# Feed-forward RMS-norm scale reworked: mean square, root, reciprocal and broadcast carried as three 192-token rows instead of token columns

A Trainium2 kernel in raw Bass, reviewed for correctness before it was run.

## The reference

~~~python
import jax, jax.numpy as jnp
from jax import lax
import numpy as np
D_MODEL = 1024
BATCH = 1
SEQ = 512
DEPTH = 2
DEC_BATCH = 1
DEC_SEQ = 64
PAST_LEN = 256
CHUNK = 64
EPS = 1e-6
ROPE_THETA = 10000.0
D_FF = 2816
NEG = -1e30
MLP_CHUNK = 128
A_GROUPS = 4
A_GDIM = 64
A_WIDTH = A_GROUPS * A_GDIM
B_HEADS = 8
B_KV_HEADS = 2
B_HEAD_DIM = 64
B_GROUP = B_HEADS // B_KV_HEADS
B_Q = B_HEADS * B_HEAD_DIM
B_KV = B_KV_HEADS * B_HEAD_DIM
WINDOW = 128
C_HEADS = 4
C_Q_LORA = 384
C_KV_LORA = 128
C_NOPE = 64
C_ROPE = 32
C_V = 64
MLA_Q_BLOCK = 128
SPLIT_SIZES = (A_WIDTH, A_WIDTH, B_Q, B_KV, B_KV, C_Q_LORA, C_KV_LORA, C_ROPE)
D_IN = sum(SPLIT_SIZES)
D_MIX = A_WIDTH + B_Q + C_HEADS * C_V
kernel_name = "hymba_chunk_stream_encoder_step"
def rmsnorm(x, g):
    xf = x.astype(jnp.float32)
    y = xf * lax.rsqrt(jnp.mean(xf * xf, axis=-1, keepdims=True) + EPS)
    return (y * g.astype(jnp.float32)).astype(x.dtype)
def rope(x, pos):
    d = x.shape[-1]
    half = d // 2
    inv = ROPE_THETA ** (-2.0 * jnp.arange(half, dtype=jnp.float32) / d)
    ang = pos.astype(jnp.float32)[:, None] * inv[None, :]
    cos = jnp.cos(ang)[:, None, :]
    sin = jnp.sin(ang)[:, None, :]
    xf = x.astype(jnp.float32)
    x1, x2 = xf[..., :half], xf[..., half:]
    return jnp.concatenate([x1 * cos - x2 * sin, x2 * cos + x1 * sin], axis=-1).astype(x.dtype)
def ffn_half(x, g, wg, wu, wd):
    h = rmsnorm(x, g)
    return x + 0.5 * ((jax.nn.silu(h @ wg) * (h @ wu)) @ wd)
def split_proj(z):
    offs = [int(o) for o in np.cumsum(SPLIT_SIZES)[:-1]]
    return jnp.split(z, offs, axis=-1)
def chunk_mask(n):
    i = jnp.arange(n)
    return (i[None, :] // CHUNK) <= (i[:, None] // CHUNK)
def chunk_mlp_prompt(u, v, ws, bs):
    B, S, _ = v.shape
    n = S // MLP_CHUNK
    w = jnp.where(chunk_mask(MLP_CHUNK)[None], ws, 0.0).astype(v.dtype)
    vb = v.reshape(B, n, MLP_CHUNK, A_GROUPS, A_GDIM)
    mixed = jnp.einsum('gij,bnjgc->bnigc', w, vb) + bs.T[None, None, :, :, None]
    return u * mixed.reshape(B, S, A_WIDTH)
def chunk_mlp_sample(u, v, ws, bs):
    B, T, _ = v.shape
    w = jnp.where(chunk_mask(T)[None], ws[:, :T, :T], 0.0).astype(v.dtype)
    vb = v.reshape(B, T, A_GROUPS, A_GDIM)
    mixed = jnp.einsum('gij,bjgc->bigc', w, vb) + bs[:, :T].T[None, :, :, None]
    return u * mixed.reshape(B, T, A_WIDTH)
def attend_sinks(q, k, v, sink, valid):
    s = jnp.einsum('...qhgd,...khd->...hgqk', q, k).astype(jnp.float32) * (B_HEAD_DIM ** -0.5)
    if valid is not None:
        s = jnp.where(valid, s, NEG)
    sk = sink.astype(jnp.float32).reshape(B_KV_HEADS, B_GROUP)[:, :, None, None]
    m = jnp.maximum(jnp.max(s, axis=-1, keepdims=True), sk)
    p = jnp.exp(s - m)
    den = jnp.sum(p, axis=-1, keepdims=True) + jnp.exp(sk - m)
    return jnp.einsum('...hgqk,...khd->...qhgd', (p / den).astype(v.dtype), v)
def swa_prompt(q, k, v, sink):
    B, S = q.shape[:2]
    n = S // CHUNK
    wc = WINDOW // CHUNK
    qb = q.reshape(B, n, CHUNK, B_KV_HEADS, B_GROUP, B_HEAD_DIM)
    pad = ((0, 0), (wc * CHUNK, 0), (0, 0), (0, 0))
    kp = jnp.pad(k, pad).reshape(B, n + wc, CHUNK, B_KV_HEADS, B_HEAD_DIM)
    vp = jnp.pad(v, pad).reshape(B, n + wc, CHUNK, B_KV_HEADS, B_HEAD_DIM)
    kb = jnp.concatenate([kp[:, j:j + n] for j in range(wc + 1)], axis=2)
    vb = jnp.concatenate([vp[:, j:j + n] for j in range(wc + 1)], axis=2)
    kpos = (jnp.arange(n)[:, None] - wc) * CHUNK + jnp.arange((wc + 1) * CHUNK)[None, :]
    valid = (kpos >= 0)[None, :, None, None, None, :]
    o = attend_sinks(qb, kb, vb, sink, valid)
    return o.reshape(B, S, B_Q)
def swa_sample(q, k, v, ck, cv, sink):
    B, T = q.shape[:2]
    qb = q.reshape(B, T, B_KV_HEADS, B_GROUP, B_HEAD_DIM)
    kk = jnp.concatenate([ck, k], axis=1)
    vv = jnp.concatenate([cv, v], axis=1)
    return attend_sinks(qb, kk, vv, sink, None).reshape(B, T, B_Q)
def mla_attend(q_lat, q_pe, ckv, kpe, mask):
    s = (jnp.einsum('...qhr,...kr->...hqk', q_lat, ckv)
         + jnp.einsum('...qhp,...kp->...hqk', q_pe, kpe)).astype(jnp.float32) * ((C_NOPE + C_ROPE) ** -0.5)
    if mask is not None:
        s = jnp.where(mask, s, NEG)
    p = jax.nn.softmax(s, axis=-1).astype(ckv.dtype)
    return jnp.einsum('...hqk,...kr->...qhr', p, ckv)
def mla_prompt(q_lat, q_pe, ckv, kpe):
    B, S, H, R = q_lat.shape
    nb = S // MLA_Q_BLOCK
    kchunk = jnp.arange(S) // CHUNK
    def blk(args):
        i, ql, qp = args
        qchunk = (i * MLA_Q_BLOCK + jnp.arange(MLA_Q_BLOCK)) // CHUNK
        mask = (kchunk[None, :] <= qchunk[:, None])[None, None]
        return mla_attend(ql, qp, ckv, kpe, mask)
    def to_blocks(t):
        return jnp.swapaxes(t.reshape((B, nb, MLA_Q_BLOCK) + t.shape[2:]), 0, 1)
    o = lax.map(blk, (jnp.arange(nb), to_blocks(q_lat), to_blocks(q_pe)))
    return jnp.swapaxes(o, 0, 1).reshape(B, S, H, R)
def token_mix(z, pos, ws, bs, sink, g_q, w_uq, w_uk, w_uv, g_kv, cache):
    B, T = z.shape[:2]
    u, va, q, k, vb, cq, ckv_raw, kpe_raw = split_proj(z)
    q = rope(q.reshape(B, T, B_HEADS, B_HEAD_DIM), pos)
    k = rope(k.reshape(B, T, B_KV_HEADS, B_HEAD_DIM), pos)
    vb = vb.reshape(B, T, B_KV_HEADS, B_HEAD_DIM)
    qc = (rmsnorm(cq, g_q) @ w_uq).reshape(B, T, C_HEADS, C_NOPE + C_ROPE)
    q_nope, q_pe = qc[..., :C_NOPE], rope(qc[..., C_NOPE:], pos)
    q_lat = jnp.einsum('bthn,hrn->bthr', q_nope, w_uk)
    ckv = rmsnorm(ckv_raw, g_kv)
    kpe = rope(kpe_raw[:, :, None, :], pos)[:, :, 0, :]
    if cache is None:
        a = chunk_mlp_prompt(u, va, ws, bs)
        b = swa_prompt(q, k, vb, sink)
        c_lat = mla_prompt(q_lat, q_pe, ckv, kpe)
        w = min(WINDOW, T)
        state = (k[:, T - w:], vb[:, T - w:], ckv, kpe)
    else:
        ck, cv, cckv, ckpe = cache
        a = chunk_mlp_sample(u, va, ws, bs)
        b = swa_sample(q, k, vb, ck, cv, sink)
        c_lat = mla_attend(q_lat, q_pe, jnp.concatenate([cckv, ckv], axis=1),
                           jnp.concatenate([ckpe, kpe], axis=1), None)
        state = (k, vb, ckv, kpe, va)
    c = jnp.einsum('bthr,hrv->bthv', c_lat, w_uv).reshape(B, T, C_HEADS * C_V)
    return jnp.concatenate([a, b, c], axis=-1), state
def layer(h, pos, cache, n1, w1g, w1u, w1d, nm, w_in, ws, bs, sink, g_q, w_uq, w_uk, w_uv, g_kv,
          w_out, n2, w2g, w2u, w2d):
    h = ffn_half(h, n1, w1g, w1u, w1d)
    z = rmsnorm(h, nm) @ w_in
    m, st = token_mix(z, pos, ws, bs, sink, g_q, w_uq, w_uk, w_uv, g_kv, cache)
    h = h + m @ w_out
    h = ffn_half(h, n2, w2g, w2u, w2d)
    return h, st
def setup_inputs(seed: int = 0) -> dict:
    key = jax.random.key(seed)
    ks = iter(jax.random.split(key, 32))
    def nrm(shape, scale):
        return jax.random.normal(next(ks), shape, jnp.float32) * scale
    def gain(shape):
        return 1.0 + nrm(shape, 0.02)
    swa_c = min(WINDOW, PAST_LEN)
    return {
        "x_prompt": nrm((BATCH, SEQ, D_MODEL), 1.0),
        "x_sample": nrm((DEC_BATCH, DEC_SEQ, D_MODEL), 1.0),
        "cache_swa_k": nrm((DEPTH, DEC_BATCH, swa_c, B_KV_HEADS, B_HEAD_DIM), 1.0),
        "cache_swa_v": nrm((DEPTH, DEC_BATCH, swa_c, B_KV_HEADS, B_HEAD_DIM), 1.0),
        "cache_mla_ckv": nrm((DEPTH, DEC_BATCH, PAST_LEN, C_KV_LORA), 1.0),
        "cache_mla_kpe": nrm((DEPTH, DEC_BATCH, PAST_LEN, C_ROPE), 1.0),
        "norm_ffn1": gain((DEPTH, D_MODEL)),
        "w1_gate": nrm((DEPTH, D_MODEL, D_FF), D_MODEL ** -0.5),
        "w1_up": nrm((DEPTH, D_MODEL, D_FF), D_MODEL ** -0.5),
        "w1_down": nrm((DEPTH, D_FF, D_MODEL), D_FF ** -0.5),
        "norm_mix": gain((DEPTH, D_MODEL)),
        "w_in": nrm((DEPTH, D_MODEL, D_IN), D_MODEL ** -0.5),
        "cm_w_s": nrm((DEPTH, A_GROUPS, MLP_CHUNK, MLP_CHUNK), MLP_CHUNK ** -0.5),
        "cm_b": 1.0 + nrm((DEPTH, A_GROUPS, MLP_CHUNK), 0.1),
        "swa_sink": nrm((DEPTH, B_HEADS), 0.5),
        "mla_norm_q": gain((DEPTH, C_Q_LORA)),
        "mla_w_uq": nrm((DEPTH, C_Q_LORA, C_HEADS * (C_NOPE + C_ROPE)), C_Q_LORA ** -0.5),
        "mla_w_uk": nrm((DEPTH, C_HEADS, C_KV_LORA, C_NOPE), C_KV_LORA ** -0.5),
        "mla_w_uv": nrm((DEPTH, C_HEADS, C_KV_LORA, C_V), C_KV_LORA ** -0.5),
        "mla_norm_kv": gain((DEPTH, C_KV_LORA)),
        "w_out": nrm((DEPTH, D_MIX, D_MODEL), D_MIX ** -0.5),
        "norm_ffn2": gain((DEPTH, D_MODEL)),
        "w2_gate": nrm((DEPTH, D_MODEL, D_FF), D_MODEL ** -0.5),
        "w2_up": nrm((DEPTH, D_MODEL, D_FF), D_MODEL ** -0.5),
        "w2_down": nrm((DEPTH, D_FF, D_MODEL), D_FF ** -0.5),
        "norm_final": gain((D_MODEL,)),
    }
def reference(x_prompt, x_sample, cache_swa_k, cache_swa_v, cache_mla_ckv, cache_mla_kpe,
              norm_ffn1, w1_gate, w1_up, w1_down, norm_mix, w_in, cm_w_s, cm_b, swa_sink,
              mla_norm_q, mla_w_uq, mla_w_uk, mla_w_uv, mla_norm_kv, w_out,
              norm_ffn2, w2_gate, w2_up, w2_down, norm_final):
    S = x_prompt.shape[1]
    T = x_sample.shape[1]
    past = cache_mla_ckv.shape[2]
    pos_p = jnp.arange(S, dtype=jnp.int32)
    pos_s = past + jnp.arange(T, dtype=jnp.int32)
    hp, hs = x_prompt, x_sample
    st_p, st_s = [], []
    for l in range(DEPTH):
        wts = (norm_ffn1[l], w1_gate[l], w1_up[l], w1_down[l], norm_mix[l], w_in[l],
               cm_w_s[l], cm_b[l], swa_sink[l], mla_norm_q[l], mla_w_uq[l], mla_w_uk[l],
               mla_w_uv[l], mla_norm_kv[l], w_out[l], norm_ffn2[l], w2_gate[l], w2_up[l], w2_down[l])
        hp, sp = layer(hp, pos_p, None, *wts)
        hs, ss = layer(hs, pos_s, (cache_swa_k[l], cache_swa_v[l], cache_mla_ckv[l], cache_mla_kpe[l]), *wts)
        st_p.append(sp)
        st_s.append(ss)
    y_prompt = rmsnorm(hp, norm_final)
    y_sample = rmsnorm(hs, norm_final)
    swa_k_prompt = jnp.stack([s[0] for s in st_p])
    swa_v_prompt = jnp.stack([s[1] for s in st_p])
    mla_ckv_prompt = jnp.stack([s[2] for s in st_p])
    mla_kpe_prompt = jnp.stack([s[3] for s in st_p])
    swa_k_sample = jnp.stack([s[0] for s in st_s])
    swa_v_sample = jnp.stack([s[1] for s in st_s])
    mla_ckv_sample = jnp.stack([s[2] for s in st_s])
    mla_kpe_sample = jnp.stack([s[3] for s in st_s])
    chunkmlp_v_sample = jnp.stack([s[4] for s in st_s])
    return (y_prompt, y_sample, swa_k_prompt, swa_v_prompt, mla_ckv_prompt, mla_kpe_prompt,
            swa_k_sample, swa_v_sample, mla_ckv_sample, mla_kpe_sample, chunkmlp_v_sample)
_drawn_inputs = setup_inputs
def setup_inputs(seed=0):
    import zlib
    import numpy as np
    out = dict(_drawn_inputs(seed))
    spreads = {}
    factors = {'norm_ffn1': 4.591,
     'swa_sink': 64.0,
     'mla_norm_q': 8.0,
     'mla_norm_kv': 2.875,
     'norm_ffn2': 5.832,
     'norm_final': 7.832,
     'cache_swa_k': 4.142,
     'cache_swa_v': 3.46,
     'cache_mla_ckv': 6.667,
     'cache_mla_kpe': 8.0,
     'cm_b': 4.206}
    for name, (base, spread) in spreads.items():
        noise = np.random.default_rng([zlib.crc32(name.encode()), seed]).standard_normal(out[name].shape)
        drawn = base * np.exp(spread * noise) if base else spread * noise
        out[name] = __import__('jax').numpy.asarray(drawn.astype(out[name].dtype))
    for name, factor in factors.items():
        out[name] = (out[name] * factor).astype(out[name].dtype)
    return out
~~~

## The kernel before

This version passed the check below.

Parts that the change does not touch are left out, as marked.

~~~python
from contextlib import ExitStack
import concourse.bass as bass
import numpy as np
from concourse import mybir
F32 = mybir.dt.float32
F32R = mybir.dt.float32r
ACT = mybir.ActivationFunctionType
ALU = mybir.AluOpType
AX_X = mybir.AxisListType.X
P = 128
D_MODEL, D_FF, DEPTH = 1024, 2816, 2
SEQ, DEC = 512, 64
NT = SEQ + DEC
HALF = NT // 2
KD = D_MODEL // P
KF = D_FF // P
CHUNK = 64
EPS = 1e-6
A_WIDTH, A_GROUPS, A_GDIM = 256, 4, 64
B_HEADS, B_KV_HEADS, B_DIM = 8, 2, 64
B_GROUP = B_HEADS // B_KV_HEADS
C_HEADS, C_Q, C_KV, C_NOPE, C_ROPE, C_V = 4, 384, 128, 64, 32, 64
KQ = C_Q // P
WINDOW, PAST = 128, 256
B_SCALE = float(B_DIM) ** -0.5
C_SCALE = float(C_NOPE + C_ROPE) ** -0.5
NEG = -1e30
COL_U, COL_VA, COL_Q, COL_K = 0, 256, 512, 1024
COL_V, COL_CQ, COL_CKV, COL_KPE = 1152, 1280, 1664, 1792
ROW_B, ROW_C = A_WIDTH, A_WIDTH + B_HEADS * B_DIM
TILES = [(t * P, min(P, NT - t * P)) for t in range(5)]
RAW, RING = 2, 4
SLOT = 8 * P
WIN = ["k", "v", "q0", "q1", "q2", "q3", "va0", "va1", "u0", "u1", "ckv", "cq0", "cq1", "cq2", "kpe", "qn"]
DOWN_SLOTS = 2 * KD
F1D = 0
ZIN = F1D + DOWN_SLOTS
AB = ZIN + len(WIN)
CC = AB + 6
F2D = CC + 2
SLOTS = F2D + DOWN_SLOTS
assert all(x % RING == 0 for x in (F1D, ZIN, AB, F2D, SLOTS))
MP = KF // 2
SETS = 2 * MP
KP = KD // 2
PHASE = 7 * SETS
A11, A12, S1, S2, S3, S4, A22 = range(7)
B11, B21, B22, T1, T2, T3, T4 = range(7)
ALONE, FIRST, SECOND, THIRD = range(4)
DOWN_ORDER = [16, 17, 18, 19] + list(range(7)) + [20, 21, 15]
DOWN_K = 7
NP = len(DOWN_ORDER)
BLOCK_K = 7
EVEN_K, ODD_K = slice(BLOCK_K, BLOCK_K + KD, 2), slice(BLOCK_K + 1, BLOCK_K + KD, 2)
DOWN_PAIR = [0, 1, 3, 2, 2, 2, 2, 3]
H_PARTS = 8
# ... lines 57 to 66 left out
PRODUCTS = {A11: (B11, ALONE, None), A12: (B21, FIRST, 0), S1: (T1, SECOND, 0), S2: (T2, FIRST, 1),
            S3: (T3, SECOND, 1), S4: (B22, THIRD, 0), A22: (T4, THIRD, 1)}
C11, C12, C21, C22, U2, U4, U3, P1 = range(8)
def is_plain(layer, w):
    return w == 1 or layer == 0
def plain_before(layer, w):
    return layer + w
def set_number(layer, w, i, b):
    return layer * (2 * SETS) + (w * SETS + b) + 2 * i
def slot_dmas(s):
# ... lines 77 to 89 left out
RAW_PER_LAYER = [sum(slot_dmas(s) for s in range(SLOTS) if s % RAW == r) for r in range(RAW)]
# ... lines 91 to 93 left out
MSLOTS = WIN + ["A0", "A1", "B0", "B1", "B2", "B3", "C0", "C1"]
UNITS = 2 * len(TILES)
MLA_TILES = [1, 3, 4, 2, 0]
PLAN = """z:k@0 w:q0 sumx@1 w:q1 sw:k z:v@2 w:q2 rot:k z:q0@0 tw@2 z:q1@1 w:q3 sw:q1 rot:q1 w:va0 tc@2 w:va1 sw:q0
# ... lines 98 to 105 left out
MIX = [t.partition("@")[0] for t in PLAN]
PAIRS = {t.partition("@")[0]: int(t.partition("@")[2]) for t in PLAN if "@" in t}
SWAPPED = ("k", "q0", "q1", "q2", "q3")
# ... lines 109 to 149 left out
SLOT_STEPS = {ZIN + n: [f"z:{z}"] for n, z in enumerate(WIN)}
# ... lines 151 to 154 left out
SLOT_STARTS = {min(steps, key=MIX.index): s for s, steps in SLOT_STEPS.items()}
SLOT_ENDS = {max(steps, key=MIX.index): s for s, steps in SLOT_STEPS.items()}
# ... lines 157 to 160 left out
PE_STEPS = [s for s in MIX if s not in SLOT_ENDS and s in PAIRS]
SCORES = [s for s in MIX if split(s)[0] in ("S", "MS")]
EXPS = [s for s in MIX if split(s)[0] in ("E", "ME")]
TURNS = [s for s in MIX if split(s)[0] in ("T", "MT")]
VALUES = [s.replace("T:", "O:") for s in TURNS]
# ... lines 166 to 176 left out
ACT_STEPS = [x for s in MIX for x in scalar_ops(s)]
DVE_STEPS = [x for s in MIX for x in vector_ops(s)]
# ... lines 179 to 237 left out
AHEAD = [1, 2]
G_FFN1, G_MIX, G_FFN2, G_Q, G_KV = 0, 24, 40, 56, 62
N_GAINS = 64
def build(nc, a, outs):
    ctx = ExitStack()
    with ctx:
        def at(name, shape, dtype, offset):
            return nc.alloc_sbuf_tensor_at(name, shape, dtype, offset=offset)
        def sb(name, shape, dtype=F32):
            return ctx.enter_context(nc.sbuf_tensor(name, shape, dtype))
        U = NT * 4
        ACT_BYTES, X_BYTES, TEMP_BYTES = 2 * KF * U, 2 * KD * U, 2 * U
        RING_BYTES = RING * SLOT * 4
# ... lines 251 to 291 left out
        UNIT = 7 * HALF * 4
# ... lines 293 to 356 left out
        KEYS = PAST + NT
# ... lines 358 to 371 left out
        ps = [ctx.enter_context(nc.psum_tensor(f"pair{p}", [P, 2, 512], F32)) for p in range(4)]
        def halves(p):
            return ps[p][:, :, 0:HALF]
        def two(t):
            return t.rearrange("p (a n) -> p a n", a=2)
        def flat(p):
            return ps[p][:, :, :].rearrange("p a n -> p (a n)")
        def sem(name):
            return ctx.enter_context(nc.semaphore(name))
# ... lines 381 to 396 left out
        b12_high, b12_ready = sem("b12_high"), sem("b12_ready")
        t_even, t_odd, t_sum = sem("t_even"), sem("t_odd"), sem("t_sum")
        t_high = [sem(f"t_high{n}") for n in range(4)]
        t_ready = [sem(f"t_ready{n}") for n in range(7)]
        fh_ready, f_ready = sem("hidden_high_ready"), sem("hidden_ready")
        c_part_done = sem("c_part_done")
        cleared = sem("sq_sum_cleared")
        pe_step, act_step, dve_step = sem("pe_step"), sem("act_step"), sem("dve_step")
        sign_made = sem("sign_made")
        swap_in = [sem(f"swap_in{j}") for j in range(2)]
        mix_in, table_in, mix_stored = sem("mix_in"), sem("table_in"), sem("mix_stored")
        y_done, y_stored, y_scale = sem("y_done"), sem("y_stored"), sem("y_scale")
        spread_made, rms_spread, scale_made = sem("spread_made"), sem("rms_spread"), sem("scale_made")
        parts_kept = sem("parts_kept")
        y_ready, out_scaled = sem("y_ready"), sem("out_scaled")
        y_left, y_right = sem("y_left"), sem("y_right")
        down_in = sem("down_in")
        d_high, d_sum, d_used = sem("down_chunk_high"), sem("down_chunk_sum"), sem("down_chunk_used")
        d_low = sem("down_chunk_low")
        d_left, d_out, d_scaled, h_part = sem("down_left"), sem("down_out"), sem("down_scaled"), sem("h_part")
        dt_sum, dt_high, dt_ready = sem("down_t_sum"), sem("down_t_high"), sem("down_t_ready")
        h_by_act, plain_low = sem("h_by_act"), sem("plain_low")
        def stand_alone(eng):
            eng.sem_inc(waits_passed, 1)
        def slot_done(eng, layer, s, ahead=0):
            eng.wait_ge(slot_used, layer * SLOTS + ahead + (RING + s + 1))
        def pe_did(eng, layer, name):
            if name in SLOT_ENDS:
                slot_done(eng, layer, SLOT_ENDS[name])
            else:
                eng.wait_ge(pe_step, layer * len(PE_STEPS) + (PE_STEPS.index(name) + 1))
        def act_did(eng, layer, name):
            eng.wait_ge(act_step, layer * len(ACT_STEPS) + (ACT_STEPS.index(name) + 1))
        def dve_did(eng, layer, name):
            eng.wait_ge(dve_step, layer * len(DVE_STEPS) + (DVE_STEPS.index(name) + 1))
        def updates(layer, phase):
            return KD + layer * (3 * KD) + KD * phase
        MIX_IN_FIRST = 16 * 17
        N_MIX_IN = MIX_IN_FIRST + 16 * 3
        N_STORES = 9
        block = ctx.enter_context(nc.Block())
        @block.sync
        def _(sp):
            sp.dma_start(ident[:, :], a["const"][0]).then_inc(ident_in, 16)
            sp.dma_start(x_tok[0:DEC, 4, :], a["x_sample"][0]).then_inc(x_sample_in, 16)
            for row, name in ((0, "norm_ffn1"), (G_MIX, "norm_mix"), (G_FFN2, "norm_ffn2"),
# ... lines 443 to 445 left out
            sp.dma_start(g_rows[2 * KD:3 * KD, :], a["norm_final"].rearrange("(m p) -> m p", p=P)).then_inc(gain_rows_in, 16)
            sp.dma_start(mean_d[:, :], a["const"][3]).then_inc(consts_in, 16)
            sp.dma_start(rot64[:, :], a["const"][1]).then_inc(consts_in, 16)
            sp.dma_start(rep32[:, :], a["const"][4, 0:C_ROPE]).then_inc(consts_in, 16)
# ... lines 450 to 624 left out
        def _(pool):
# ... lines 626 to 636 left out
            def plain_lows(layer, w, b):
                q = set_number(layer, w, 0, b)
                for n in range(2):
# ... lines 640 to 643 left out
                    if b == 1:
                        pool.wait_ge(plain_low, 3 * plain_before(layer, w) + n + 2)
                        pool.wait_ge(low_by_pool, 2 * q + n)
                        pool.sem_inc(low_by_pool, 1)
# ... lines 648 to 666 left out
        def _(act):
            def high(layer, s, ahead=0):
                act.wait_ge(raw_loaded[s % RAW], raw_goal(layer, s, ahead))
                act.wait_ge(slot_used, layer * SLOTS + ahead + (s + 1))
                n = slot_size(s % SLOTS)
                nc.scalar.activation(wh[s % RING][:, 0:n], raw[s % RAW][:, raw_from(s):raw_from(s) + n], ACT.Copy).then_inc(high_ready, 1)
            def gain_at(col):
                return gains[:, col:col + 1] if isinstance(col, int) else gains[:, bass.ds(col, 1)]
            def square(m, count):
                act.wait_ge(h_ready, count + (m + 1))
                nc.scalar.activation(squares[m][:, :], h[:, m, :], ACT.Square).then_inc(sq_made, 1)
            def square_in_turn(m, count, added):
                act.wait_ge(h_ready, count + (m + 1))
                act.wait_ge(sq_added, added + (m + 1))
                stand_alone(act)
                nc.scalar.activation(sq_tmp[:, :], h[:, m, :], ACT.Square).then_inc(sq_made, 1)
            def absorb(m, count, gain_col):
                act.wait_ge(h_ready, count + (m + 1))
                nc.scalar.activation(xh[:, m, :], h[:, m, :], ACT.Copy, scale=gain_at(gain_col + m)).then_inc(xh_ready, 1)
            def even(ph, p, count, gain_col):
                act.wait_ge(h_ready, count + (2 * p + 1))
                nc.scalar.activation(tf[p // 2][:, seat(p), 1, B11, :], h[:, 2 * p, 0:HALF], ACT.Copy, scale=gain_at(gain_col + 2 * p)).then_inc(t_even, 1)
                act.wait_ge(t_even, ph * KP + (p + 1))
                nc.scalar.activation(tr[p // 2][:, seat(p), 0, B11, :], tf[p // 2][:, seat(p), 1, B11, :], ACT.Copy).then_inc(t_high[0], 1)
            def even_combined(ph, p):
                act.wait_ge(t_sum, ph * (4 * KP) + (4 * p + 1))
                nc.scalar.activation(tr[p // 2][:, seat(p), 0, T1, :], tf[p // 2][:, seat(p), 1, T1, :], ACT.Copy).then_inc(t_high[2], 1)
            def odd(ph, p, count, gain_col):
                act.wait_ge(h_ready, count + (2 * p + 2))
                nc.scalar.activation(tf[p // 2][:, seat(p), 1, B21:T1, :], two(h[:, 2 * p + 1, :]), ACT.Copy, scale=gain_at(gain_col + 2 * p + 1)).then_inc(t_odd, 1)
                act.wait_ge(t_odd, ph * KP + (p + 1))
                nc.scalar.activation(tr[p // 2][:, seat(p), 0, B21:T1, :], tf[p // 2][:, seat(p), 1, B21:T1, :], ACT.Copy).then_inc(t_high[1], 1)
            def combined(ph, p):
                act.wait_ge(t_sum, ph * (4 * KP) + (4 * p + 4))
                nc.scalar.activation(tr[p // 2][:, seat(p), 0, T2:, :], tf[p // 2][:, seat(p), 1, T2:, :], ACT.Copy).then_inc(t_high[3], 1)
            def chunk(q, b, j):
                if j in (A11, A12, A22):
                    act.wait_ge(set_in[b], 8 * q + (16 - 8 * b))
                    src = set_raw[b][:, :, int(j != A11), P:] if j == A22 else set_raw[b][:, :, int(j != A11), 0:P]
                else:
                    act.wait_ge(chunk_sum, 4 * q + (j - S1 + 1))
                    src = cf[:, j]
                nc.scalar.activation(ch[:, j], src, ACT.Copy).then_inc(chunk_high, 1)
            def root(count, sums, parts):
                act.wait_ge(sum_done, 2 * count + 2)
                nc.scalar.activation(root_tok[:, 0:4], sums[:, 0:4], ACT.Sqrt, bias=eps[:, 0:1], scale=float(parts)).then_inc(root_done, 1)
                nc.scalar.activation(root_tok[0:DEC, 4:5], sums[0:DEC, 4:5], ACT.Sqrt, bias=eps[0:DEC, 0:1], scale=float(parts)).then_inc(root_done, 1)
            def spread(count):
                act.wait_ge(rms_ready, count + 1)
                for t, (t0, n) in enumerate(TILES):
                    ins = nc.scalar.activation(sq_tmp[0:n, t0:t0 + n], ident[0:n, 0:n], ACT.Copy, scale=root_tok[0:n, t:t + 1])
                ins.then_inc(spread_made, 1)
            def keep_scale(ph, part, pair, half):
                act.wait_ge(scale_made, 2 * ph + part + 1)
                dst, src = (rms[:, 0:SEQ], ps[pair][:, 0, :]) if part == 0 else (rms[:, SEQ:NT], ps[pair][:, half, 0:DEC])
                nc.scalar.activation(dst, src, ACT.Copy, scale=float(D_MODEL)).then_inc(rms_spread, 1)
            def gate_up(layer, w, base_slot):
                ph = 2 * layer + w
                def silu(i, n):
                    c = 2 * i + (ph * KF + n)
                    act.wait_ge(g_scaled, c + 1)
                    g = acc[1][:, 2 * n:2 * n + 2, :]
                    nc.scalar.activation(g, g, ACT.Silu).then_inc(silu_done, 1)
                def during(i, b):
                    q = set_number(layer, w, i, b)
                    opens = isinstance(i, int) and i == 0
                    last = isinstance(i, int) and i == MP - 1 and b == 1
                    def done(j):
                        act.wait_ge(chunk_used, 7 * q + (j + 1))
                    done(A11)
                    if last:
                        act.wait_ge(out_made, 4 * q)
                        stand_alone(act)
                    nc.scalar.activation(acc[b][:, P1, :], ps[ALONE][:, b, 0:HALF], ACT.Copy).then_inc(left_made, 1)
                    if last:
                        for k in DOWN_ORDER[:4]:
# ... lines 743 to 752 left out
                        split_hidden(ph, 1)
                        split_hidden(ph, 2)
                        silu(MP - 1, 0)
                        silu(MP - 1, 1)
                        return
                    chunk(q + 1, 1 - b, A11)
                    if b == 0 and not opens:
                        silu(i - 1, 0)
                        silu(i - 1, 1)
                    done(A12)
                    chunk(q + 1, 1 - b, A12)
                    if opens and b == 0:
                        root(ph, ps[ALONE][:, 1, 0:5], 1)
                    for j in (S1, S2, S3, S4):
                        chunk(q + 1, 1 - b, j)
                        if opens and b == 1 and j == S1:
                            spread(3 * layer + 2 * w)
                        if opens and b == 1 and j == S4:
                            keep_scale(ph, 0, ALONE, 0)
                    done(A22)
                    chunk(q + 1, 1 - b, A22)
                    if opens and b == 1:
                        keep_scale(ph, 1, ALONE, 0)
                if is_plain(layer, w):
                    gain_col = layer * KD + (G_FFN1, G_FFN2)[w]
                    plain_tiles(layer, w, gain_col, updates(layer, (-1, 1)[w]),
                                (lambda r: slot_done(act, layer, CC - 2 + r)) if w else (lambda r: None))
                    during(1, 0)
                    during(1, 1)
# ... lines 782 to 789 left out
            def split_hidden(ph, k):
                act.wait_ge(prod_ready, ph * KF + (k + 1))
                stand_alone(act)
                nc.scalar.activation(fh[:, k, :], hid[:, k, :], ACT.Copy).then_inc(fh_ready, 1)
            def block_high(ph, t):
                act.wait_ge(prod_ready, (ph + 1) * KF)
# ... lines 796 to 803 left out
                else:
                    dst, src = td[:, :, 0, t - T1, :], tdf[:, :, 1, t - T1, :]
                nc.scalar.activation(dst, src, ACT.Copy).then_inc(dt_high, 1)
            def down_chunk(ph, g, j):
                n = down_set(ph, g)
# ... lines 809 to 811 left out
                else:
                    act.wait_ge(d_sum, 4 * n + (j - S1 + 1))
                    src = cf[:, down_unit(g, j)]
                nc.scalar.activation(ch[:, down_unit(g, j)], src, ACT.Copy).then_inc(d_high, 1)
            def down(layer, w, base_slot, tail):
                ph = 2 * layer + w
# ... lines 818 to 914 left out
            def plain_chunks(q, b, n):
                act.wait_ge(set_in[b], 8 * q + (16 - 8 * b))
                src = set_raw[b][:, :, :, n * P:(n + 1) * P].rearrange("p q e c -> p e q c")
                nc.scalar.activation(ch[:, 4 * b + 2 * n:4 * b + 2 * n + 2], src, ACT.Copy).then_inc(chunk_high, (3, 4)[n])
            def opening(ph, q, count, gain_col, ahead, free):
                for p in range(KP):
                    act.wait_ge(h_ready, count + (2 * p + 1))
                    for half, (dst, signal) in enumerate(((tr[p // 2][:, seat(p), 0, B11, :], t_high[0]), (b12[:, p, 0, :], b12_high))):
                        nc.scalar.activation(dst, h[:, 2 * p, half * HALF:(half + 1) * HALF], ACT.Copy, scale=gain_at(gain_col + 2 * p)).then_inc(signal, 1)
                    ahead(2 * p)
                    act.wait_ge(h_ready, count + (2 * p + 2))
                    nc.scalar.activation(tr[p // 2][:, seat(p), 0, B21:T1, :], two(h[:, 2 * p + 1, :]), ACT.Copy, scale=gain_at(gain_col + 2 * p + 1)).then_inc(t_high[1], 1)
                    ahead(2 * p + 1)
                    if p in (1, 2):
# ... lines 929 to 932 left out
            def plain_tiles(layer, w, gain_col, count, free):
                ph, q = 2 * layer + w, set_number(layer, w, 0, 0)
                def full(p):
                    nc.scalar.activation(x_even[:, p, :], h[:, 2 * p, 0:HALF], ACT.Copy, scale=gain_at(gain_col + 2 * p)).then_inc(t_even, 1)
                    nc.scalar.activation(x_odd[:, p], two(h[:, 2 * p + 1, :]), ACT.Copy, scale=gain_at(gain_col + 2 * p + 1)).then_inc(t_odd, 1)
                def keep_up(n):
                    act.wait_ge(chunk_used, 7 * q + (3, 7)[n])
                    nc.scalar.activation(acc[0][:, 2 * n:2 * n + 2, :], halves(n), ACT.Copy).then_inc(left_made, 1)
                def combined_of(p):
                    even_combined(ph, p)
                    combined(ph, p)
                full(0)
                full(1)
                free(2)
                plain_chunks(q + 1, 1, 0)
                keep_up(0)
                combined_of(0)
                act.wait_ge(sum_done, 2 * ph + 1)
                nc.scalar.activation(two(rms[0:96, :]), halves(3)[0:96], ACT.Copy).then_inc(parts_kept, 1)
                free(3)
                plain_chunks(q + 1, 1, 1)
                combined_of(1)
                full(2)
                full(3)
                keep_up(1)
                combined_of(2)
                root(ph, ps[ALONE][:, 0, 0:5], D_MODEL // 32)
                combined_of(3)
                spread(3 * layer + 2 * w)
                chunk(q + 2, 0, A11)
                chunk(q + 2, 0, A12)
                for j in (S1, S2):
                    chunk(q + 2, 0, j)
                keep_scale(ph, 0, FIRST, 0)
                keep_scale(ph, 1, FIRST, 1)
                for j in (S3, S4):
                    chunk(q + 2, 0, j)
                act.wait_ge(chunk_used, 7 * q + 14)
                chunk(q + 2, 0, A22)
            def mixing(layer):
                def did(name):
                    pe_did(act, layer, name)
                def emit(ins, name):
                    assert ACT_STEPS[emitted[0]] == name, (ACT_STEPS[emitted[0]], name)
                    emitted[0] += 1
                    ins.then_inc(act_step, 1)
                emitted = [0]
                def copy(out, src, name, **kw):
# ... lines 981 to 985 left out
                for step in MIX:
# ... lines 987 to 1019 left out
                    if kind == "E":
                        i, jj, t0, nq, keys = swa_unit(arg)
                        W = sum(n for _, n in keys)
# ... lines 1023 to 1030 left out
                    if kind == "ME":
                        i, pair, t0, nq, keys = mla_unit(arg)
                        W = sum(n for _, n in keys)
# ... lines 1034 to 1128 left out
            nc.scalar.activation(root_tok[:, 0:4], ps[3][:, 0, 0:4], ACT.Sqrt, bias=eps[:, 0:1]).then_inc(root_done, 1)
            nc.scalar.activation(root_tok[0:DEC, 4:5], ps[3][0:DEC, 0, 4:5], ACT.Sqrt, bias=eps[0:DEC, 0:1]).then_inc(root_done, 1)
            act.wait_ge(y_scale, 1)
            for t, (t0, n) in enumerate(TILES):
                act.wait_ge(y_done, t + 1)
                nc.scalar.activation(y_tok[0:n, t, 0:512], ps[t % 4][0:n, 0, :], ACT.Copy, scale=root_tok[0:n, t:t + 1]).then_inc(y_left, 1)
        @block.tensor
        def _(pe):
            pe.sem_inc(slot_used, RING)
            def product(p, tiles3, first=True, last=True, before=None):
                n = len(tiles3)
                for k, (w_h, w_l, x_h, x_l) in enumerate(tiles3):
# ... lines 1141 to 1158 left out
            def gate_up(layer, w, x_count):
                ph = 2 * layer + w
                def one_set(i, b):
# ... lines 1162 to 1165 left out
                    for j in range(7):
# ... lines 1167 to 1173 left out
                        if j == A11 and not opens:
                            pe.wait_ge(left_made, q - 1)
                            if isinstance(i, int) and i == 1 and b == 0 and not is_plain(layer, w):
                                pe.wait_ge(rms_spread, 2 * ph + 2)
                        if j == A12 and after_plain:
                            pe.wait_ge(rms_spread, 2 * ph + 2)
                        if after_plain and j in (A12, S1, S4):
                            pe.wait_ge(*{A12: (left_made, q), S1: (g_scaled, ph * KF + 1), S4: (g_scaled, ph * KF + 2)}[j])
                        if j == A11 and opens and b == 1:
                            pe.wait_ge(root_done, 2 * ph + 2)
                        if not first and j in (A12, S1, S4):
                            pe.wait_ge(out_made, 4 * q - 4 + {A12: 1, S1: 3, S4: 4}[j])
                        out = ps[pair][:, b if pair == ALONE else half, 0:HALF]
                        for p in range(KP):
                            if first or after_plain:
                                pe.wait_ge(t_ready[B21 if t == B22 else t], ph * KP + (p + 1))
                            for n, (c, x) in enumerate(((ch, 0), (ch, 1), (cl, 0))):
                                mm = nc.tensor.matmul(out, c[:, j, p, :], tr[p // 2][:, seat(p), x, t, :], start=p == 0 and n == 0,
                                                      stop=p == KP - 1 and n == 2)
                        mm.then_inc(chunk_used, 1)
                        if first and j == S4:
                            mean_square()
                        if opens and b == 1 and j in (S4, A22):
                            spread_scale(int(j == A22))
                def mean_square():
                    pe.wait_ge(sq_added, 2 * KD * layer + 1)
                    for t, (t0, n) in enumerate(TILES):
                        mm = nc.tensor.matmul(ps[ALONE][0:n, 1, t:t + 1], sq_sum[:, t0:t0 + n], mean_d[:, 0:1], start=True, stop=True)
                    mm.then_inc(sum_done, 2)
                def spread_scale(part):
                    if part == 0:
                        pe.wait_ge(spread_made, ph + 1)
                        for t0, n in TILES[:4]:
                            mm = nc.tensor.matmul(ps[ALONE][:, 0, t0:t0 + n], mean_d[:, :], sq_tmp[:, t0:t0 + n], start=True, stop=True)
                    else:
                        pe.wait_ge(rms_spread, 2 * ph + 1)
                        mm = nc.tensor.matmul(ps[ALONE][:, 0, 0:DEC], mean_d[0:DEC, :], sq_tmp[0:DEC, SEQ:NT], start=True, stop=True)
                    mm.then_inc(scale_made, 1)
                def plain_tile(b, n):
                    q = set_number(layer, w, 0, b)
                    pe.wait_ge(h_ready, x_count + (5 + 2 * b + n))
                    if b == 0 and n == 0:
                        pe.wait_ge(plain_low, 3 * plain_before(layer, w) + 1)
                    elif b == 1:
                        pe.wait_ge(plain_low, 3 * plain_before(layer, w) + n + 2)
                    else:
                        pe.wait_ge(low_by_pool, 2 * q + (n + 1))
                    arrival = b == 0 and n == 0
                    order = [(e, p) for p in range(KP) for e in range(2)] if arrival else [(e, p) for e in range(2) for p in range(KP)]
                    for at_k, (e, p) in enumerate(order):
# ... lines 1224 to 1226 left out
                                    pe.wait_ge(signal, count + (p + 1))
                            for k, (c, x) in enumerate(((ch, 0), (ch, 1), (cl, 0))):
                                for half in range(2):
                                    src = tr[p // 2][:, seat(p), x, B21 + half, :] if e else b12[:, p, x, :] if half else tr[p // 2][:, seat(p), x, B11, :]
                                    mm = nc.tensor.matmul(ps[2 * b + n][:, half, 0:HALF], c[:, j, p, :], src,
                                                          start=at_k == 0 and k == 0, stop=at_k == KD - 1 and k == 2)
                    mm.then_inc(chunk_used, (3, 4)[n])
                if is_plain(layer, w):
                    plain_tile(0, 0)
                    plain_tile(0, 1)
                    pe.wait_ge(sq_made, x_count + KD)
                    pe.wait_ge(h_ready, x_count + KD)
                    for turn in range(3):
                        for half in range(2):
                            for m in range(3 * turn, min(3 * turn + 3, KD)):
                                r = slice(m % 3 * 32, (m % 3 + 1) * 32)
                                mm = nc.tensor.matmul(ps[3][r, half, 0:HALF], mean_d[:, 0:32], squares[m][:, half * HALF:(half + 1) * HALF],
                                                      start=turn == 0, stop=m + 3 >= KD)
                    mm.then_inc(sum_done, 1)
                    plain_tile(1, 0)
                    pe.wait_ge(parts_kept, plain_before(layer, w) + 1)
                    pe.wait_ge(left_made, set_number(layer, w, 0, 0) + 1)
                    for t, (t0, n) in enumerate(TILES):
                        mm = nc.tensor.matmul(ps[ALONE][0:n, 0, t:t + 1], rms[0:96, t0:t0 + n], mean_d[0:96, 0:1], start=True, stop=True)
                    mm.then_inc(sum_done, 1)
                    plain_tile(1, 1)
                    pe.wait_ge(root_done, 2 * ph + 2)
                    pe.wait_ge(spread_made, ph + 1)
                    pe.wait_ge(left_made, set_number(layer, w, 0, 0) + 2)
                    for t, (t0, n) in enumerate(TILES):
                        dst = ps[FIRST][:, 0, t0:t0 + n] if t < 4 else ps[FIRST][:, 1, 0:n]
                        mm = nc.tensor.matmul(dst, mean_d[0:n, :], sq_tmp[0:n, t0:t0 + n], start=True, stop=True)
                    mm.then_inc(scale_made, 2)
                    one_set(1, 0)
                    one_set(1, 1)
                else:
                    one_set(0, 0)
                    one_set(0, 1)
                    one_set(1, 0)
                    one_set(1, 1)
                with pe.Fori(2, MP) as i:
                    for b in range(2):
                        one_set(i, b)
            def release(mm):
                mm.then_inc(slot_used, 1)
            def down(layer, w, base_slot, phase):
# ... lines 1273 to 1286 left out
                def block_set(g):
                    n = down_set(ph, g)
                    for j in range(7):
# ... lines 1290 to 1311 left out
                        mm.then_inc(d_used, 1)
                pe.wait_ge(left_made, q + 1)
                for m, ks in ((0, DOWN_ORDER[:4]), (1, DOWN_ORDER[:4]), (0, DOWN_ORDER[4:]), (1, DOWN_ORDER[4:])):
                    if m and ks[0] == 16:
# ... lines 1316 to 1332 left out
            def mixing(layer):
                s = ZIN
                for step in MIX:
# ... lines 1336 to 1427 left out
                    elif kind == "MS":
                        i, pair, t0, nq, keys = mla_unit(arg)
                        W = sum(n for _, n in keys)
# ... lines 1431 to 1547 left out
        def _(dve):
# ... lines 1549 to 1595 left out
            def block_third(ph, g):
# ... lines 1597 to 1602 left out
                for e in range(2):
                    part = down_acc[:, 3 * e:3 * e + 2, :]
                    nc.vector.scalar_tensor_tensor(out=part, in0=part, scalar=0.5, in1=two(rms[:, :]), op0=ALU.mult, op1=ALU.mult).then_inc(d_scaled, 1)
                for e in range(2):
                    m, part = 2 * g + e, down_acc[:, 3 * e:3 * e + 2, :]
# ... lines 1608 to 1610 left out
                    ins = nc.vector.tensor_tensor(two_h(m), part, two_h(m), ALU.add)
                    ins.then_inc(h_ready if m < 5 else h_part, 1)
            def down_combine(ph, g, j):
                n = down_set(ph, g)
# ... lines 1615 to 1624 left out
                else:
                    dve.wait_ge(d_sum, 4 * n + 2)
                    ins = nc.vector.tensor_tensor(cf[:, u[S4]], blk(1, 0), cf[:, u[S2]], ALU.subtract)
                ins.then_inc(d_sum, 1)
            def down_low(ph, g, j):
                n, u = down_set(ph, g), down_unit(g, j)
# ... lines 1631 to 1635 left out
            def block_sum(ph, t):
# ... lines 1637 to 1646 left out
                else:
                    dve.wait_ge(dt_sum, 4 * ph + 3)
                    ins = nc.vector.tensor_tensor(b12_, b21, full(T2), ALU.subtract)
                ins.then_inc(dt_sum, 1)
            def block_low(ph, t):
                dve.wait_ge(dt_high, 6 * ph + {B11: 1, B21: 2, T1: 3, T2: 4, T3: 5, T4: 6}[t])
# ... lines 1653 to 1660 left out
                    out, src, high = td[:, :, 1, t - T1, :], tdf[:, :, 1, t - T1, :], td[:, :, 0, t - T1, :]
                nc.vector.tensor_tensor(out, src, high.bitcast(F32), ALU.subtract).then_inc(dt_ready, 1)
            def two_h(m):
                if isinstance(m, int):
                    return two(h[:, m, :])
                return h[:, m, :].rearrange("p o (a n) -> p (o a) n", a=2)
            def clear_sum(count):
                nc.vector.memset(sq_sum[:, :], 0.0).then_inc(cleared, 1)
                dve.wait_ge(cleared, count + 1)
                stand_alone(dve)
            def make_scale(ph):
                dve.wait_ge(root_done, 2 * ph + 2)
                nc.vector.reciprocal(root_tok[:, :], root_tok[:, :]).then_inc(rms_ready, 1)
            def block(b, k, m):
                return set_raw[b][:, :, k, m * P:(m + 1) * P]
            def combine(q, b, j):
                dve.wait_ge(set_in[b], 8 * q + (16 - 8 * b))
                if j == S1:
                    ins = nc.vector.tensor_tensor(cf[:, S1], block(b, 0, 1), block(b, 1, 1), ALU.add)
                elif j == S2:
                    dve.wait_ge(chunk_sum, 4 * q + 1)
                    ins = nc.vector.tensor_tensor(cf[:, S2], cf[:, S1], block(b, 0, 0), ALU.subtract)
                elif j == S3:
                    ins = nc.vector.tensor_tensor(cf[:, S3], block(b, 0, 1), block(b, 0, 0), ALU.subtract)
                else:
                    dve.wait_ge(chunk_sum, 4 * q + 2)
                    ins = nc.vector.tensor_tensor(cf[:, S4], block(b, 1, 0), cf[:, S2], ALU.subtract)
                ins.then_inc(chunk_sum, 1)
            def chunk_low(q, b, j):
                dve.wait_ge(chunk_high, 7 * q + (j + 1))
# ... lines 1691 to 1693 left out
                nc.vector.tensor_tensor(cl[:, j], src, ch[:, j].bitcast(F32), ALU.subtract).then_inc(low_by_dve, 1)
            def gain_of(col):
                return gains[:, col:col + 1]
            def even_sum(ph, p, count, gain_col, x=None):
# ... lines 1698 to 1711 left out
            def t_low(ph, p, t):
# ... lines 1713 to 1715 left out
                dve.wait_ge(t_high[{B11: 0, B21: 1, T1: 2}.get(t, 3)], ph * KP + (p + 1))
                nc.vector.tensor_tensor(tr[p // 2][:, seat(p), 1, part, :], tf[p // 2][:, seat(p), 1, part, :], tr[p // 2][:, seat(p), 0, part, :].bitcast(F32), ALU.subtract).then_inc(t_ready[t], 1)
            def t_low_of_two(ph, p, t):
                dve.wait_ge(t_high[2 if t == T1 else 3], ph * KP + (p + 2))
                nc.vector.tensor_tensor(tr[p // 2][:, :, 1, t, :], tf[p // 2][:, :, 1, t, :], tr[p // 2][:, :, 0, t, :].bitcast(F32),
                                        ALU.subtract).then_inc(t_ready[t], 2)
            def gate_up(layer, w, base_slot):
# ... lines 1723 to 1729 left out
                def first_sums(q, b):
                    dve.wait_ge(left_made, q + 1)
                    nc.vector.tensor_tensor(acc[b][:, C11:U2 + 1:U2, :], halves(FIRST), acc[b][:, P1:P1 + 1, :].broadcast_to([P, 2, HALF]),
                                            ALU.add).then_inc(out_made, 1)
# ... lines 1734 to 2011 left out
            def mixing(layer):
# ... lines 2013 to 2027 left out
                for step in MIX:
# ... lines 2029 to 2117 left out
                    elif kind in ("S", "MS"):
# ... lines 2119 to 2121 left out
                        W = sum(n for _, n in keys)
# ... lines 2123 to 2141 left out
                    elif kind in ("E", "ME"):
# ... lines 2143 to 2145 left out
                        W = sum(n for _, n in keys)
# ... lines 2147 to 2216 left out
_INS = ["x_prompt", "x_sample", "cache_swa_k", "cache_swa_v", "cache_mla_ckv", "cache_mla_kpe",
# ... lines 2218 to 2220 left out
_OUTS = [(1, SEQ, D_MODEL), (1, DEC, D_MODEL),
# ... lines 2222 to 2225 left out
def matrices():
# ... lines 2227 to 2233 left out
    out[4, :C_ROPE] = np.tile(np.eye(C_ROPE), 4)
    return out
def rope_tables():
    pos = np.concatenate([np.arange(SEQ), PAST + np.arange(DEC)]).astype(np.float32)
    out = []
    for d in (B_DIM, C_ROPE):
# ... lines 2240 to 2242 left out
        for f in (np.cos, np.sin):
            out.append(np.tile(f(ang).astype(np.float32), (P // half, 1)))
    return np.stack(out)
def kernel(**inputs):
# ... lines 2247 to 2254 left out
    for name, value in given.items():
        v = _np.ascontiguousarray(value)
        arrays[f"in_{name}_dram"] = v
        args[name] = nc.dram_tensor(f"in_{name}_dram", v.shape, _mybir.dt.from_np(v.dtype), kind="ExternalInput").ap()
    outs = [nc.dram_tensor(f"out_{i}_dram", shape, _mybir.dt.float32, kind="ExternalOutput").ap()
# ... lines 2260 to 2264 left out
~~~

## The change

The change shortens the chain that makes the per-token RMS scale for the feed-forward halves. The mean square is accumulated directly into three 32-partition groups of 192 tokens each, so one Sqrt and one reciprocal on a [96, 192] block of `sq_tmp` replace the token-column `root_tok`, the diagonal `spread` and the second reduction through `rms`. The broadcast to all partitions becomes a matmul that selects row 32g with a repeated identity column. The semaphores `spread_made` and `parts_kept` are no longer needed.

~~~diff
--- before.py
+++ after.py
@@ -11,8 +11,9 @@
 D_MODEL, D_FF, DEPTH = 1024, 2816, 2
 SEQ, DEC = 512, 64
 NT = SEQ + DEC
 HALF = NT // 2
+THIRD_T = NT // 3
 KD = D_MODEL // P
 KF = D_FF // P
 CHUNK = 64
 EPS = 1e-6
@@ -405,10 +406,9 @@
         sign_made = sem("sign_made")
         swap_in = [sem(f"swap_in{j}") for j in range(2)]
         mix_in, table_in, mix_stored = sem("mix_in"), sem("table_in"), sem("mix_stored")
         y_done, y_stored, y_scale = sem("y_done"), sem("y_stored"), sem("y_scale")
-        spread_made, rms_spread, scale_made = sem("spread_made"), sem("rms_spread"), sem("scale_made")
-        parts_kept = sem("parts_kept")
+        rms_spread, scale_made = sem("rms_spread"), sem("scale_made")
         y_ready, out_scaled = sem("y_ready"), sem("out_scaled")
         y_left, y_right = sem("y_left"), sem("y_right")
         down_in = sem("down_in")
         d_high, d_sum, d_used = sem("down_chunk_high"), sem("down_chunk_sum"), sem("down_chunk_used")
@@ -706,21 +706,15 @@
                 else:
                     act.wait_ge(chunk_sum, 4 * q + (j - S1 + 1))
                     src = cf[:, j]
                 nc.scalar.activation(ch[:, j], src, ACT.Copy).then_inc(chunk_high, 1)
-            def root(count, sums, parts):
+            def root(count, sums):
                 act.wait_ge(sum_done, 2 * count + 2)
-                nc.scalar.activation(root_tok[:, 0:4], sums[:, 0:4], ACT.Sqrt, bias=eps[:, 0:1], scale=float(parts)).then_inc(root_done, 1)
-                nc.scalar.activation(root_tok[0:DEC, 4:5], sums[0:DEC, 4:5], ACT.Sqrt, bias=eps[0:DEC, 0:1], scale=float(parts)).then_inc(root_done, 1)
-            def spread(count):
-                act.wait_ge(rms_ready, count + 1)
-                for t, (t0, n) in enumerate(TILES):
-                    ins = nc.scalar.activation(sq_tmp[0:n, t0:t0 + n], ident[0:n, 0:n], ACT.Copy, scale=root_tok[0:n, t:t + 1])
-                ins.then_inc(spread_made, 1)
+                nc.scalar.activation(sq_tmp[0:96, 0:THIRD_T], sums, ACT.Sqrt, bias=eps[0:96, 0:1]).then_inc(root_done, 2)
             def keep_scale(ph, part, pair, half):
                 act.wait_ge(scale_made, 2 * ph + part + 1)
-                dst, src = (rms[:, 0:SEQ], ps[pair][:, 0, :]) if part == 0 else (rms[:, SEQ:NT], ps[pair][:, half, 0:DEC])
-                nc.scalar.activation(dst, src, ACT.Copy, scale=float(D_MODEL)).then_inc(rms_spread, 1)
+                dst, src = (rms[:, 0:2 * THIRD_T], ps[pair][:, 0, 0:2 * THIRD_T]) if part == 0 else (rms[:, 2 * THIRD_T:NT], ps[pair][:, half, 0:THIRD_T])
+                nc.scalar.activation(dst, src, ACT.Copy).then_inc(rms_spread, 1)
             def gate_up(layer, w, base_slot):
                 ph = 2 * layer + w
                 def silu(i, n):
                     c = 2 * i + (ph * KF + n)
@@ -761,13 +755,11 @@
                         silu(i - 1, 1)
                     done(A12)
                     chunk(q + 1, 1 - b, A12)
                     if opens and b == 0:
-                        root(ph, ps[ALONE][:, 1, 0:5], 1)
+                        root(ph, ps[ALONE][0:96, 1, 0:THIRD_T])
                     for j in (S1, S2, S3, S4):
                         chunk(q + 1, 1 - b, j)
-                        if opens and b == 1 and j == S1:
-                            spread(3 * layer + 2 * w)
                         if opens and b == 1 and j == S4:
                             keep_scale(ph, 0, ALONE, 0)
                     done(A22)
                     chunk(q + 1, 1 - b, A22)
@@ -946,20 +938,17 @@
                 free(2)
                 plain_chunks(q + 1, 1, 0)
                 keep_up(0)
                 combined_of(0)
-                act.wait_ge(sum_done, 2 * ph + 1)
-                nc.scalar.activation(two(rms[0:96, :]), halves(3)[0:96], ACT.Copy).then_inc(parts_kept, 1)
+                root(ph, ps[3][0:96, 0, 0:THIRD_T])
                 free(3)
                 plain_chunks(q + 1, 1, 1)
                 combined_of(1)
                 full(2)
                 full(3)
                 keep_up(1)
                 combined_of(2)
-                root(ph, ps[ALONE][:, 0, 0:5], D_MODEL // 32)
                 combined_of(3)
-                spread(3 * layer + 2 * w)
                 chunk(q + 2, 0, A11)
                 chunk(q + 2, 0, A12)
                 for j in (S1, S2):
                     chunk(q + 2, 0, j)
@@ -1194,22 +1183,28 @@
                         if first and j == S4:
                             mean_square()
                         if opens and b == 1 and j in (S4, A22):
                             spread_scale(int(j == A22))
+                def sum_thirds(pair, half, parts):
+                    for m, src in enumerate(parts):
+                        for g in range(3):
+                            mm = nc.tensor.matmul(ps[pair][32 * g:32 * g + 32, half, 0:THIRD_T], mean_d[:, 0:32], src[:, g * THIRD_T:(g + 1) * THIRD_T],
+                                                  start=m == 0, stop=m == len(parts) - 1)
+                    mm.then_inc(sum_done, 2)
                 def mean_square():
                     pe.wait_ge(sq_added, 2 * KD * layer + 1)
-                    for t, (t0, n) in enumerate(TILES):
-                        mm = nc.tensor.matmul(ps[ALONE][0:n, 1, t:t + 1], sq_sum[:, t0:t0 + n], mean_d[:, 0:1], start=True, stop=True)
-                    mm.then_inc(sum_done, 2)
+                    sum_thirds(ALONE, 1, [sq_sum])
+                def spread_thirds(part, pair, half):
+                    pe.wait_ge(rms_ready, 3 * layer + 2 * w + 1)
+                    for g in ((0, 1), (2,))[part]:
+                        col = (g % 2) * THIRD_T
+                        mm = nc.tensor.matmul(ps[pair][:, half, col:col + THIRD_T], ident[0:96, 32 * g:32 * g + 1].broadcast_to([96, P]),
+                                              sq_tmp[0:96, 0:THIRD_T], start=True, stop=True)
+                    mm.then_inc(scale_made, 1)
                 def spread_scale(part):
-                    if part == 0:
-                        pe.wait_ge(spread_made, ph + 1)
-                        for t0, n in TILES[:4]:
-                            mm = nc.tensor.matmul(ps[ALONE][:, 0, t0:t0 + n], mean_d[:, :], sq_tmp[:, t0:t0 + n], start=True, stop=True)
-                    else:
+                    if part:
                         pe.wait_ge(rms_spread, 2 * ph + 1)
-                        mm = nc.tensor.matmul(ps[ALONE][:, 0, 0:DEC], mean_d[0:DEC, :], sq_tmp[0:DEC, SEQ:NT], start=True, stop=True)
-                    mm.then_inc(scale_made, 1)
+                    spread_thirds(part, ALONE, 0)
                 def plain_tile(b, n):
                     q = set_number(layer, w, 0, b)
                     pe.wait_ge(h_ready, x_count + (5 + 2 * b + n))
                     if b == 0 and n == 0:
@@ -1235,29 +1230,15 @@
                     plain_tile(0, 0)
                     plain_tile(0, 1)
                     pe.wait_ge(sq_made, x_count + KD)
                     pe.wait_ge(h_ready, x_count + KD)
-                    for turn in range(3):
-                        for half in range(2):
-                            for m in range(3 * turn, min(3 * turn + 3, KD)):
-                                r = slice(m % 3 * 32, (m % 3 + 1) * 32)
-                                mm = nc.tensor.matmul(ps[3][r, half, 0:HALF], mean_d[:, 0:32], squares[m][:, half * HALF:(half + 1) * HALF],
-                                                      start=turn == 0, stop=m + 3 >= KD)
-                    mm.then_inc(sum_done, 1)
+                    sum_thirds(3, 0, squares)
                     plain_tile(1, 0)
-                    pe.wait_ge(parts_kept, plain_before(layer, w) + 1)
-                    pe.wait_ge(left_made, set_number(layer, w, 0, 0) + 1)
-                    for t, (t0, n) in enumerate(TILES):
-                        mm = nc.tensor.matmul(ps[ALONE][0:n, 0, t:t + 1], rms[0:96, t0:t0 + n], mean_d[0:96, 0:1], start=True, stop=True)
-                    mm.then_inc(sum_done, 1)
+                    pe.wait_ge(root_done, 2 * ph + 2)
                     plain_tile(1, 1)
-                    pe.wait_ge(root_done, 2 * ph + 2)
-                    pe.wait_ge(spread_made, ph + 1)
                     pe.wait_ge(left_made, set_number(layer, w, 0, 0) + 2)
-                    for t, (t0, n) in enumerate(TILES):
-                        dst = ps[FIRST][:, 0, t0:t0 + n] if t < 4 else ps[FIRST][:, 1, 0:n]
-                        mm = nc.tensor.matmul(dst, mean_d[0:n, :], sq_tmp[0:n, t0:t0 + n], start=True, stop=True)
-                    mm.then_inc(scale_made, 2)
+                    for part in range(2):
+                        spread_thirds(part, FIRST, part)
                     one_set(1, 0)
                     one_set(1, 1)
                 else:
                     one_set(0, 0)
@@ -1669,9 +1650,9 @@
                 dve.wait_ge(cleared, count + 1)
                 stand_alone(dve)
             def make_scale(ph):
                 dve.wait_ge(root_done, 2 * ph + 2)
-                nc.vector.reciprocal(root_tok[:, :], root_tok[:, :]).then_inc(rms_ready, 1)
+                nc.vector.reciprocal(sq_tmp[0:96, 0:THIRD_T], sq_tmp[0:96, 0:THIRD_T]).then_inc(rms_ready, 1)
             def block(b, k, m):
                 return set_raw[b][:, :, k, m * P:(m + 1) * P]
             def combine(q, b, j):
                 dve.wait_ge(set_in[b], 8 * q + (16 - 8 * b))
~~~

## The check

The check is the build for the chip, then a run in the instruction-level simulator with its race detector on. The run must end, and the outputs must be finite and agree with the reference within bounds. The ways it can end:

A. it passes
B. a data race: two accesses to the same memory (SBUF, PSUM or DRAM) that nothing orders, a PSUM bank conflict among them
C. a semaphore race: a wait that different increments can meet, or an increment or clear that is not ordered with a wait and can change what the wait sees
D. deadlock or hang: instructions wait on each other for ever, whether the build finds the cycle, the simulator stops, or the run times out
E. NaN or inf turns up in an output or on the way
F. wrong values: finite, but they differ from the reference by more than the check allows
G. a read of memory that was never written or still holds another tile's data, or an access out of bounds
H. the build refuses the kernel: no space, an operand or instruction that the hardware rules do not allow, or a check of the builder such as low-precision accumulation
I. the chip stops the program with an error

## The review, before the run

**Values.** `sum_thirds` puts tokens 192g..192g+191 on partitions 32g..32g+31, and the old non-plain root used scale 1, so `mean_d` holds 1/1024. The plain path sums all eight `squares` into the same mean, so dropping `scale=float(parts)` is right. `ident[0:96, 32g:32g+1]` selects row 32g with weight 1, so dropping `scale=float(D_MODEL)` in `keep_scale` is right too. All 96 rows of `sq_tmp` are written before the K=96 matmul, so the zero weights meet finite numbers. Columns 0:384 and 384:576 cover NT=576, and part 0 still contains the first half of 288.

**PSUM accumulation.** The three groups are open together in one bank but in different quadrants. The PSUM page of the Trainium skill limits a first matmul's clear to the bank and the quadrants it writes. The old code used the same form. In `spread_thirds`, the g=1 start clears bits and leaves g=0's data intact.

**ps[3], plain path.** The sums go to half 0. ACT reads them in `root(ph, ps[3][0:96, 0, 0:THIRD_T])`. PE meanwhile writes ps[2], then does `pe.wait_ge(root_done, 2 * ph + 2)` before `plain_tile(1, 1)` reuses ps[3]. Safe.

**FIRST, plain path.** PE waits for `left_made` +2, so `keep_up(1)` has finished. Part 0 is in bank 0 and part 1 in bank 1, so ACT may read one while PE writes the other. A12 of the next set waits `rms_spread, 2 * ph + 2`. ALONE is no longer written here, so dropping the earlier `left_made` +1 wait is harmless.

**ALONE, non-plain path.** Bank 1 is protected by the `root_done` wait at A11 of set (0,1). Part 0 in bank 0 follows the ACT copy through `root_done` and `rms_ready`. Part 1 overwrites columns 0:192 only after `rms_spread, 2 * ph + 1`. Set (1,0) waits +2.

**Counts.** Each half gives `sum_done` +2, `root_done` +2, `rms_ready` +1, `scale_made` +1+1 and `rms_spread` +1+1. The totals match the old ones, so the final norm's `root_done` goals still hold. The PE wait `3 * layer + 2 * w + 1` equals the goal `spread` used.

**Deadlock.** ACT's `root` stands where the copy of the partial sums stood and waits for the same PE progress. The one wait shown for DVE's reciprocal is for this earlier root. PE waits for `rms_ready` after `plain_tile(1, 1)`. ACT blocks on `scale_made` only in `keep_scale`. No cycle appears.

**ch after the removed ACT wait.** Chunks A11, A12, S1 and S2 of set q+2 write slots 0..3, released by `chunk_used` 7q+7 in `keep_up(1)`. S3 and S4 follow `keep_scale`, after both plain tiles of set 1. A22 waits 7q+14.

**sq_tmp.** Writers are ACT root, then DVE in place; the reader is PE. The chain is `root_done`, `rms_ready`, `scale_made`. On the non-plain path the last square has been added before `mean_square` runs (`2 * KD * layer + 1`, 17 for layer 1, if the count carries one initial increment as `square_in_turn` suggests). Later ACT squares follow the `scale_made` waits.

**Least trusted place.** On the plain path `sq_tmp` is now live from just after `combined_of(0)` until PE's spread, across `full(2)`, `full(3)` and the remaining combinations. Before, the old `spread` wrote it only after `combined_of(3)`. Its allocation is not shown. If it overlaid `x_even`, whose 4 × 288 fp32 would exactly fill `TEMP_BYTES = 2 * U`, the root would be overwritten. Nothing visible says so, and overlap with `squares` is harmless because `sum_done` follows their last read.

**Smaller doubts.** A zero-step stationary operand must be accepted by the builder; the DVE code already uses `broadcast_to`, and no rule in the matmul documentation forbids it. Omitted lines might still use `spread`, but the old `spread_made` goal of `ph + 1` leaves room for only two calls per layer, both shown.

A 78%, B 7%, C 1%, D 3%, E 1%, F 4%, G 1%, H 4%, I 1%.

Forecast: A

## The result

The version passed the check. It also gave the right result on a Trainium2 chip.

## Why

The largest risk is memory reused across the reworked chain. On the plain path `sum_thirds(3, 0, squares)` writes partitions 0:96, columns 0:192, in half 0 of `ps[3]`, and ACT reads them in `root(ph, ps[3][0:96, 0, 0:THIRD_T])`. PE cannot overwrite them, because `pe.wait_ge(root_done, 2 * ph + 2)` now stands before `plain_tile(1, 1)`. The old order guarded that tile with `parts_kept`. Dropping that semaphore without moving the `root_done` wait up would have left no direct wait between that product and the root's read.

Removing ACT's late root also removed a wait that came after `plain_tile(1, 0)`. The `ch` slots still have guards. Set q uses slots 0 to 3, and `keep_up(1)` waits for `chunk_used` 7q+7 before A11, A12, S1 and S2 of set q+2 are written there. S3 and S4 (slots 4 and 5) follow `keep_scale`, whose broadcast PE issues after both tiles of set q+1. A22 has its own wait, 7q+14. Had S3 been moved ahead of `keep_scale`, nothing shown would order it after `plain_tile(1, 0)`.

In the other path, half 1 of `ps[ALONE]` is held until the root by the `root_done` wait at A11 of the second opening set. Part 1 of the broadcast reuses columns 0:192 of half 0. `pe.wait_ge(rms_spread, 2 * ph + 1)` keeps it behind the copy of part 0. Without that wait the scales of tokens 0..191 could be replaced by those of tokens 384..575. On the plain path part 1 goes to the other bank, `spread_thirds(part, FIRST, part)`, so ACT may copy part 0 meanwhile.

The three sums share a bank but lie in different 32-partition quadrants, so one group's `start=m == 0` does not clear another's state. The g=1 broadcast starts in the same bank as g=0. By the PSUM page of the Trainium skill that clears bits and not data, and g=0 is already complete.

The numbers hold because the non-plain root used scale 1 before, so a sum through `mean_d` is already a mean over 1024 features. On the plain path all eight `squares` are accumulated, so `parts` is no longer needed. The old broadcast used `mean_d` and undid its 1/1024 with `scale=float(D_MODEL)`; the new one uses a column of `ident`, and the factor is gone with it. Keeping the factor would have made the scale 1024 times too large.

Rows 0:96 of `sq_tmp` are all written by `root`, and the contraction is exactly those 96 rows. With K=128 the rows 96..127 would have entered with zero weights, and a NaN there would survive the zero.

Counts are unchanged: `sum_done` +2, `root_done` +2, `rms_ready` +1, `scale_made` +2 and `rms_spread` +2 per half. PE's new goal, `3 * layer + 2 * w + 1`, equals the one ACT's `spread` waited for. For these halves `rms_ready` comes from a DVE reciprocal whose one wait shown is for the root (its place in DVE's stream is left out), and ACT reaches that root in code order before the same half's `scale_made` waits.

The evidence does not settle where `sq_tmp` is allocated. The passing run showed no harm from an overlap there but does not show the layout. The waits of the DVE readers of `rms` are also left out, although columns 384:512 moved from part 0 to part 1. No run with a wait left out is shown, so the slips above are not run.

## On a chip

This version gave the right result on a Trainium2 chip, so nothing remains open for that run. The ScalarE page of the Trainium skill describes the hardware's Sqrt as a table with a loose error budget. One chip run leaves open orders that it happens not to exercise, a point for which nothing shown gives a measurement.

## The review in hindsight

The forecast was right. The deciding steps were the check of `ps[3]` against the moved `root_done` wait and the check of `ch` after the removed ACT wait. The second mattered because the deleted root had also delayed ACT past `plain_tile(1, 0)`, an order the diff does not advertise.

The doubt about `sq_tmp` and `x_even` was fairly kept as a doubt: the size match, 4 × 288 fp32 against `2 * U`, is real, but no line shown places the two together, and the check found no fault.

One step was thin. "part 0 still contains the first half of 288" shows the range suffices for a reader of the first half, but the review did not say that it assumes no reader takes columns 384:512 after part 0 alone. The waits of those readers are in lines left out.

## What to carry to other kernels

When a step is removed from one engine's stream, list the buffers that its wait also happened to protect, and find another wait for each. When a reduction and its broadcast change shape together, follow every scale factor from end to end. For several open accumulation groups in one PSUM bank, each with its own `start`, check that they lie in different 32-partition quadrants. For a selecting matmul with zero weights, check that every row in the contraction was written and holds finite values.
